# A change to a kernel

A Trainium2 kernel in Tile. Each change is traced through the code before it is run; then its result is given, and at the end why.

## The inputs

From the reference program:

~~~python
D_MODEL = 1024
BATCH = 1
SEQ = 1024
DEPTH = 2
N_A_LAYERS = DEPTH // 2
N_B_LAYERS = DEPTH - N_A_LAYERS
D_FF = 4 * D_MODEL
A_HEADS = 4
A_QK_DIM = D_MODEL // (2 * A_HEADS)
A_V_DIM = D_MODEL // A_HEADS
A_CHUNK = 64
A_Q_COLS = A_HEADS * A_QK_DIM
A_V_COLS = A_HEADS * A_V_DIM
A_IN_COLS = 2 * A_Q_COLS + 2 * A_V_COLS + 2 * A_HEADS
B_HEADS = 8
B_HEAD_DIM = D_MODEL // (2 * B_HEADS)
B_V_DIM = 2 * B_HEAD_DIM
B_Q_COLS = B_HEADS * 2 * B_HEAD_DIM
B_K_COLS = B_HEADS * 2 * B_HEAD_DIM
B_KV_COLS = B_K_COLS + B_HEADS * B_V_DIM
Q_BLOCK = 128
ROPE_THETA = 500000.0
ROPE_DIM = B_HEAD_DIM // 4
NORM_EPS = 1e-6
SUBLN_EPS = 1e-5
kernel_name = "yoco_mlstm_diffattn_hybrid"
~~~

The reference program's inputs, by name, type and shape:

~~~text
x: float32 [1, 1024, 1024]
c: float32 [1, 1024]
positions: int32 [1, 1024]
ada_w: float32 [2, 1024, 6144]
ada_b: float32 [2, 6144]
norm_mix_g: float32 [2, 1024]
norm_mlp_g: float32 [2, 1024]
mlp_w_up: float32 [2, 1024, 4096]
mlp_w_down: float32 [2, 4096, 1024]
mlstm_w_in: float32 [1, 1024, 3080]
mlstm_b_gates: float32 [1, 2, 4]
mlstm_head_g: float32 [1, 1024]
mlstm_w_out: float32 [1, 1024, 1024]
kv_norm_g: float32 [1024]
kv_ada_w: float32 [1024, 2048]
kv_ada_b: float32 [2048]
kv_w: float32 [1024, 2048]
diff_w_q: float32 [1, 1024, 1024]
diff_lambda: float32 [1, 4, 64]
diff_subln_g: float32 [1, 128]
diff_w_out: float32 [1, 1024, 1024]
final_norm_g: float32 [1024]
~~~

## The kernel

This version passes the check below. Parts that the changes do not touch are left out, as marked.

~~~python
import math
from contextlib import ExitStack
import concourse.bass as bass
import concourse.tile as tile
from concourse import mybir
from concourse._compat import with_exitstack
F32 = mybir.dt.float32
F32R = mybir.dt.float32r
I32 = mybir.dt.int32
AF = mybir.ActivationFunctionType
ALU = mybir.AluOpType
AX = mybir.AxisListType
PSUM = bass.MemoryType.PSUM
DRAM = bass.MemoryType.DRAM
P = 128
T = 1024
D = 1024
NB = D // P
HT = 512
# ... lines 20 to 22 left out
BH, BD, BV = 8, 64, 128
FFG = (6, 6, 5, 5, 5, 5)
LN_EXP = "natural_log_exp_and_others"
NG = 2 * AH
EPS = 1e-6
SUB_EPS = 1e-5
LAM_INIT = 0.8 - 0.6 * math.exp(-0.3 * (2 - 1))
BIG = 1e30
V_ADAB, V_KVB, V_NMIX, V_NMLP, V_KVN, V_FIN, V_HEAD, V_SUB, V_FREQ = 0, 96, 112, 128, 144, 152, 160, 168, 169
# ... lines 32 to 38 stand in the diff
    cp = ctx.enter_context(tc.tile_pool(name="cp", bufs=1))
    rawp = ctx.enter_context(tc.tile_pool(name="rawp", bufs=3))
    wp = ctx.enter_context(tc.tile_pool(name="wp", bufs=3))
    dr = ctx.enter_context(tc.tile_pool(name="dr", bufs=1, space=DRAM))
    pools = {}
    def gps():
        return pools["g"].tile([P, HT], F32, tag="g", name="gps")
    def nps():
        return pools["n"].tile([P, HT], F32, tag="n", name="nps")
    def ctile(shape, name, dt=F32):
# ... lines 49 to 62 stand in the diff
    epsc = ctile([P, 1], "epsc")
    dve.memset(epsc, EPS)
    yh = ctile([P, 2, NB, HT], "yh", F32R)
    yl = ctile([P, 2, NB, HT], "yl", F32R)
# ... lines 67 to 73 stand in the diff
    kdr = dr.tile([2, 2 * BH, BD, T], F32, tag="kdr", name="kdr")
    qdr = dr.tile([2 * BH, 2, BD, T], F32, tag="qdr", name="qdr")
    vdr = dr.tile([2, BH, P, NC, BV], F32, tag="vdr", name="vdr")
    def silu(dst, src, tmp):
        act.activation(tmp, src, AF.Sigmoid)
        dve.tensor_tensor(out=dst, in0=src, in1=tmp, op=ALU.mult)
    stmp = rawp.tile([P, D], F32, tag="raw", name="stmp")
# ... lines 81 to 90 stand in the diff
        ang = rp.tile([P, w], F32, tag="ang", name="ang")
        cos = rp.tile([P, w], F32, tag="cos", name="cos")
        sin = rp.tile([P, w], F32, tag="sin", name="sin")
        dve.tensor_copy(out=ang, in_=pi)
        dve.tensor_scalar(out=ang, in0=ang, scalar1=vc[:, V_FREQ:V_FREQ + 1], scalar2=None, op0=ALU.mult)
        MAGIC = 12582912.0
        dve.tensor_scalar(out=cos, in0=ang, scalar1=float(1.0 / (2 * math.pi)), scalar2=None, op0=ALU.mult)
        dve.tensor_scalar(out=cos, in0=cos, scalar1=MAGIC, scalar2=None, op0=ALU.add)
# ... lines 99 to 102 left out
        for cc in (c1, c2, c3):
            dve.scalar_tensor_tensor(ang, cos, -cc, ang, ALU.mult, ALU.add)
        lim = 3.1415925
        dve.tensor_scalar(out=ang, in0=ang, scalar1=lim, scalar2=-lim, op0=ALU.min, op1=ALU.max)
        act.activation(sin, ang, AF.Sin)
        dve.scalar_tensor_tensor(ang, ang, -1.0, ang, ALU.mult, ALU.max)
        dve.tensor_scalar(out=ang, in0=ang, scalar1=-1.0, scalar2=math.pi / 2, op0=ALU.mult, op1=ALU.add)
        last = act.activation(cos, ang, AF.Sin)
        for j, t in enumerate((cos, sin)):
# ... lines 112 to 125 stand in the diff
        for _ in range(k):
            if pend:
                n = pend.pop(0)
                ada_tile(n)
                if n % 8 == 7:
                    ada_bias(n)
    def mcol(l, which, nb):
        return mod[:, l * 48 + which * 8 + nb:l * 48 + which * 8 + nb + 1]
    def scale_cols(slot, sc0, g0):
        dve.scalar_tensor_tensor(acol[:, slot, :], mod[:, sc0:sc0 + 8], 1.0, vc[:, g0:g0 + 8], ALU.add, ALU.mult)
    def split(ph, pl, src):
        act.copy(out=ph, in_=src)
        dve.tensor_tensor(out=pl, in0=src, in1=f32(ph), op=ALU.subtract)
    def wload(src, shape, nbg=1):
        r = rawp.tile(shape, F32, tag="raw", name="wraw")
        sp.dma_start(out=r, in_=src)
        h = wp.tile(shape, F32R, tag="wh", name="wh")
        l = wp.tile(shape, F32R, tag="wl", name="wl")
        split(h, l, r)
        bgwork(nbg)
        return h, l
    def mm3(ps, wh, wl, a, b, first, last):
# ... lines 148 to 177 stand in the diff
            half, o = tb // 4, (tb % 4) * P
            for k in range(NB):
                wh, wl = ws[k // 4]
                a, b = yh[:, half, k, o:o + P], yl[:, half, k, o:o + P]
                pe.matmul(ps, lhsT=a, rhs=wh[:, k % 4], start=k == 0, stop=False)
# ... lines 183 to 188 stand in the diff
        else:
# ... lines 190 to 198 stand in the diff
        act.activation(r, ps, AF.Ln, bias=epsc, scale=1.0 / D)
        act.activation(r, r, AF.Exp, scale=-0.5)
        act.activation(q, r, AF.Square)
        dve.tensor_scalar(out=v, in0=ps, scalar1=1.0 / D, scalar2=EPS, op0=ALU.mult, op1=ALU.add)
        dve.scalar_tensor_tensor(v, q, -0.5, v, ALU.mult, ALU.mult)
        dve.scalar_tensor_tensor(r, v, 1.5, r, ALU.add, ALU.mult)
        return r
    def modulate1(np_, xt, rb, half, k, a, b, on_act=False):
        z = np_.tile([P, HT], F32, tag="s", name="z")
        dve.tensor_tensor(out=z, in0=xt[:, half, k], in1=rb, op=ALU.mult)
        act.activation(yh[:, half, k], z, AF.Identity, bias=b, scale=a)
        if on_act:
            act.activation(z, z, AF.Identity, bias=b, scale=a)
        else:
            dve.tensor_scalar(out=z, in0=z, scalar1=a, scalar2=b, op0=ALU.mult, op1=ALU.add)
        dve.tensor_tensor(out=yl[:, half, k], in0=z, in1=f32(yh[:, half, k]), op=ALU.subtract)
    def modulate(np_, xt, rb, half, slot, shift):
        for k in range(NB):
            modulate1(np_, xt, rb, half, k, acol[:, slot, k:k + 1], shift(k))
    def rstd_small(lp2, d1, n):
# ... lines 219 to 221 left out
        act.activation(r, r, AF.Exp, scale=-0.5)
        dve.tensor_tensor(out=w2, in0=r, in1=r, op=ALU.mult)
        dve.scalar_tensor_tensor(w2, w2, -0.5, d1, ALU.mult, ALU.mult)
        dve.scalar_tensor_tensor(r, w2, 1.5, r, ALU.add, ALU.mult)
        return r
    def load_x(xt, src):
        for half in range(2):
            for k in range(0, NB, 4):
                sp.dma_start(out=xt[:, half, k:k + 4], in_=src[:, half, k:k + 4])
# ... lines 231 to 236 stand in the diff
    kT = mp.tile([P, AH, T], F32, tag="kT", name="kT")
# ... lines 238 to 277 stand in the diff
                if nb < AH:
# ... lines 279 to 289 stand in the diff
        def v_out(h):
            off = NG if h == 0 else 0
            def f(tb, ps):
                act.copy(out=va[:, tb, h, 0:DV], in_=ps[:, off:])
                if h == 0:
                    dve.tensor_tensor(out=gt[:, tb], in0=ps[:, 0:NG], in1=bgt, op=ALU.add)
            return f
        token_major(w_v0, DV + NG, v_out(0))
# ... lines 298 to 303 left out
        act.activation(t0, t0, AF.Exp, scale=-1.0)
# ... lines 305 to 330 left out
        lp2 = ph.enter_context(tc.tile_pool(name="lp2", bufs=2))
        ps = pm.tile([P, HT], F32, tag="mb", name="mps")
        for j, (sel, src) in enumerate(((C_TRI, lf), (C_LO, lf), (C_HI, lf), (C_LAST, m))):
# ... lines 334 to 345 left out
        act.activation(em, m, AF.Exp, scale=-1.0)
        def recurrence(h):
            C = None
            for half in range(2):
# ... lines 350 to 357 left out
                qs = lp2.tile([P, 4, P], F32, tag="qs", name="qs")
# ... lines 359 to 372 left out
                kw = lp2.tile([P, 4, P], F32, tag="kw", name="kw")
# ... lines 374 to 398 left out
                dve.scalar_tensor_tensor(d1, d1, EPS, d1, ALU.mult, ALU.mult)
                dve.scalar_tensor_tensor(d1, ss, 1.0 / DV, d1, ALU.mult, ALU.add)
                dve.tensor_scalar(out=d1, in0=d1, scalar1=1e-37, scalar2=None, op0=ALU.max)
                r = rstd_small(lp2, d1, 4)
                dve.tensor_tensor(out=va[:, chs, h, 0:DV], in0=va[:, chs, h, 0:DV],
# ... lines 404 to 410 stand in the diff
            recurrence(h)
            if h + 1 < AH:
                token_major(w_v[h], DV, v_out(h + 1))
        gemm([w_o[n] for n in range(8)], NB, yhk, ylk, o_out)
    mps.close()
    def residual(np_, xt, gcol, norm):
        def f(g, half, pss):
            for i, ps in enumerate(pss):
                nb = g + i
                dve.scalar_tensor_tensor(xt[:, half, nb], ps, gcol(nb), xt[:, half, nb], ALU.mult, ALU.add)
# ... lines 421 to 431 stand in the diff
            hl = hp.tile([P, 2, max(FFG), HT], F32R, tag="hl", name="hl")
            f0, d0 = 0, 0
            for gi, n in enumerate(FFG):
                def up_out(g, half, pss):
                    for i, ps in enumerate(pss):
                        j = g + i
                        r = np_.tile([P, HT], F32, tag="s", name="r")
                        act.activation(r, ps, AF.Relu)
                        act.activation(hh[:, half, j], r, AF.Square)
# ... lines 441 to 446 stand in the diff
                    d0 += P * P * n
                last = gi == len(FFG) - 1
# ... lines 449 to 455 stand in the diff
        np_ = ph.enter_context(tc.tile_pool(name="np" + name, bufs=4))
        pools["g"] = ph.enter_context(tc.tile_pool(name="pg" + name, bufs=4, space=PSUM))
        pools["n"] = ph.enter_context(tc.tile_pool(name="pn" + name, bufs=3, space=PSUM))
# ... lines 459 to 488 stand in the diff
        return
    rps = ExitStack()
    scr = rps.enter_context(tc.tile_pool(name="scr", bufs=2, side="right"))
    cos = scr.tile([P, T], F32, tag="cos", name="cos", bufs=1)
    sin = scr.tile([P, T], F32, tag="sin", name="sin", bufs=1)
    for j, t in enumerate((cos, sin)):
        sp.dma_start(out=t, in_=tdr[j].partition_broadcast(16))
    def rope_out(dst, scale):
        def f(g, half, pss):
            tsl = slice(half * HT, half * HT + HT)
            def store(nb, src, sc):
                h = scr.tile([P, HT], F32R, tag="sh", name="sh")
                l = scr.tile([P, HT], F32R, tag="sl", name="sl")
                if sc != 1.0:
                    act.mul(out=h, in_=src, mul=sc)
                    dve.scalar_tensor_tensor(l, src, sc, f32(h), ALU.mult, ALU.subtract)
                else:
                    split(h, l, src)
                for s, t in ((0, h), (1, l)):
                    sp.dma_start(out=dst(s)[:, nb * 8:nb * 8 + 8, tsl], in_=f32(t))
            if g == 0:
                a, b = pss
                r1 = scr.tile([P, HT], F32, tag="r1", name="r1", bufs=1)
                r2 = scr.tile([P, HT], F32, tag="r2", name="r2", bufs=1)
                t = scr.tile([P, HT], F32, tag="t", name="t", bufs=1)
                dve.tensor_tensor(out=r1, in0=a, in1=cos[:, tsl], op=ALU.mult)
                dve.tensor_tensor(out=t, in0=b, in1=sin[:, tsl], op=ALU.mult)
                dve.tensor_tensor(out=r1, in0=r1, in1=t, op=ALU.subtract)
                dve.tensor_tensor(out=r2, in0=b, in1=cos[:, tsl], op=ALU.mult)
                dve.tensor_tensor(out=t, in0=a, in1=sin[:, tsl], op=ALU.mult)
                dve.tensor_tensor(out=r2, in0=r2, in1=t, op=ALU.add)
                store(0, r1, scale)
                store(1, r2, scale)
            else:
                for i, ps in enumerate(pss):
                    store(g + i, ps, scale)
        return f
    def v_store(cc):
        def f(tb, ps):
            h = scr.tile([P, 2, BV], F32R, tag="sh", name="vh")
            l = scr.tile([P, 2, BV], F32R, tag="sl", name="vl")
            split(h, l, ps.rearrange("p (h v) -> p h v", h=2))
            for s, t in ((0, h), (1, l)):
                for j in range(2):
# ... lines 533 to 551 stand in the diff
    gsub = ctile([P, 1], "gsub")
    with ExitStack() as ph:
        lamp = ph.enter_context(tc.tile_pool(name="lamp", bufs=1))
        lpt = lamp.tile([P, 4, BD], F32, tag="lpt", name="lpt")
        sp.dma_start(out=lpt, in_=lp.partition_broadcast(P))
        lam = lamp.tile([P, 2], F32, tag="lam", name="lam")
        for j in range(2):
            dve.tensor_tensor_reduce(lpt[:, 2 * j], lpt[:, 2 * j], lpt[:, 2 * j + 1], 1.0, 0.0, ALU.mult, ALU.add,
                                     lam[:, j:j + 1])
        act.activation(lam, lam, AF.Exp)
# ... lines 562 to 570 stand in the diff
                a = kp.tile([P, kl], F32R, tag=f"ka{f}", name="ka")
                b = kp.tile([P, kl], F32R, tag=f"kb{f}", name="kb")
                q = kp.tile([P, HT], F32R, tag=f"q{f}", name="q")
                sp.dma_start(out=f32(q), in_=qdr[g, :, :, half * HT:half * HT + HT].rearrange("s d t -> (s d) t"))
                for s, t in ((0, a), (1, b)):
                    for dup in range(2):
                        sp.dma_start(out=f32(t[dup * BD:dup * BD + BD]), in_=kdr[s, g, :, 0:kl])
                ka.append(a)
                kb.append(b)
                qs.append(q)
            vh = kp.tile([P, kl // P, BV], F32R, tag="vh", name="vh", bufs=1)
# ... lines 582 to 629 stand in the diff
            act.activation(sq, ops, AF.Square)
            ps = pt.tile([P, HT], F32, tag="tp", name="sps", bufs=2)
            for qb in range(4):
                pe.matmul(ps[:, qb * 2:qb * 2 + 2], lhsT=sq[:, qb * P:qb * P + P], rhs=one[:, 0:2],
                          start=True, stop=True)
            v = ap_.tile([P, 4], F32, tag="v", name="v")
            dve.scalar_tensor_tensor(v, ls[:, 0], SUB_EPS, ls[:, 0], ALU.mult, ALU.mult)
            dve.scalar_tensor_tensor(v, ps[:, 0:8].rearrange("p (q w) -> p q w", w=2)[:, :, 0], 1.0 / BV, v,
                                     ALU.mult, ALU.add)
            r = rstd_small(ap_, v, 4)
            ps = pt.tile([P, HT], F32, tag="tp", name="rps", bufs=2)
            for qb in range(4):
# ... lines 642 to 647 stand in the diff
            ap_ = ph.enter_context(tc.tile_pool(name=f"ap{half}", bufs=2))
# ... lines 649 to 657 stand in the diff
                    for i, ps in enumerate(pss):
                        nb = g + i
                        s = ap_.tile([P, HT], F32, tag="xs", name="xs")
                        sp.dma_start(out=s, in_=xdr[:, hf, nb])
                        dve.scalar_tensor_tensor(s, ps, mcol(1, 2, nb), s, ALU.mult, ALU.add)
                        sp.dma_start(out=xdr[:, hf, nb], in_=s)
                        if nb == 0:
                            act.activation(acc[hf], s, AF.Square)
                        else:
# ... lines 667 to 687 stand in the diff
    f = np.float32
    o = {}
    def cont(v):
        return np.ascontiguousarray(v)
    def station(w):
        n = w.shape[1] // P
        return cont(w.reshape(NB, P, n, P).transpose(2, 1, 0, 3))
    def moving(w, cols):
        n = w.shape[1] // cols
        return cont(w.reshape(2, 4, P, n, cols).transpose(3, 0, 2, 1, 4))
    def col(v):
# ... lines 699 to 705 stand in the diff
    cst = np.zeros((P, 8, P), f)
    cst[:, C_ID] = np.eye(P)
    cst[:, C_TRI] = np.where((s >= 64) & (s <= t), 1.0, 0.0) - np.where((s < 64) & (t < s), 1.0, 0.0)
    cst[:, C_LO] = s < 64
    cst[:, C_HI] = s >= 64
    cst[:, C_LAST] = s == P - 1
    cst[:, C_ONE] = 1.0
    cst[:, C_CAUS] = np.where(s <= t, 0.0, BIG)
    cst[:, C_NEG] = np.where(t <= s, 0.0, -BIG)
    o["cst"] = cst
    freq = np.power(f(500000.0), -np.arange(0, 16, 2, dtype=f) / f(16), dtype=f)
    freq[6:] = np.nextafter(freq[6:], f(0))
    vec = [col(a["ada_b"].reshape(-1)), col(a["kv_ada_b"]), col(a["norm_mix_g"].reshape(-1)),
           col(a["norm_mlp_g"].reshape(-1)), col(a["kv_norm_g"]), col(a["final_norm_g"]),
           col(a["mlstm_head_g"][0]), col(a["diff_subln_g"][0]), freq[i // 16][:, None]]
    o["vec"] = cont(np.concatenate(vec, axis=1))
# ... lines 722 to 729 stand in the diff
    o["w_v"] = moving(w[:, 1280:2048], DV)
    o["w_o"] = station(w[:, 2048:3072])
    o["w_mo"] = station(a["mlstm_w_out"][0])
    def rotated(w):
        return w.reshape(D, 2 * BH, 8, 8).transpose(0, 2, 1, 3).reshape(D, D)
    kw = a["kv_w"]
    o["w_kv"] = station(rotated(kw[:, 0:1024]))
    o["w_vb"] = moving(kw[:, 1024:], 256)
    o["w_q"] = station(rotated(a["diff_w_q"][0]))
    o["w_do"] = station(a["diff_w_out"][0])
    o["w_up"] = np.stack([station(a["mlp_w_up"][l]) for l in range(2)])
    dn = []
    for l in range(2):
        r, parts = 0, []
        for n in FFG:
            g = a["mlp_w_down"][l][r * P:(r + n) * P].reshape(n, P, NB, P).transpose(2, 1, 0, 3)
            parts.append(g.reshape(-1))
            r += n
# ... lines 748 to 754 stand in the diff
    import numpy as np
    import concourse.bacc as _bacc
    from concourse.bass_utils import run_bass_kernel_spmd as _run
    laid = _layout(inputs)
    nc = _bacc.Bacc("TRN2", target_bir_lowering=False, num_devices=1)
    arrays, args = {}, []
    for name in _INS:
        v = np.ascontiguousarray(laid[name])
        arrays[f"in_{name}_dram"] = v
        args.append(nc.dram_tensor(f"in_{name}_dram", v.shape, mybir.dt.from_np(v.dtype), kind="ExternalInput").ap())
    args.append(nc.dram_tensor("out_0_dram", _OUT, F32, kind="ExternalOutput").ap())
# ... lines 766 to 770 left out
~~~

## The check

Each version is built for the chip and then run in the instruction-level simulator with its race detector on. The run must end, and the outputs must be finite and agree with the reference within bounds. A version can fail by a data race, a semaphore race, a deadlock, NaN or inf, wrong values, a read of memory that it has not written, or a refusal by the build. The simulator fills memory that was never written with NaN and refuses most reads of bytes that still belong to an earlier tile. Tile gives a tile its slot at its first write; tiles of one tag take their slots in the order in which the code first writes them, while other ready work may be reordered; a deadlock over slots is found when the kernel is built. The race detector takes semaphore waits and drains, with what follows from them, as order. Queue order serves between TensorE's matmuls and transposes, except in the row-tile case below; on another engine it does not order a compute instruction's write after an earlier compute instruction's read, whatever the distance. It also counts as data races, when nothing orders them, two engines on one PSUM bank and 32-partition quadrant, reads included; two matmuls from different row tiles of one tiling mode into one bank and quadrant; and two Pool instructions in which different Q7 cores both read or both write the same 16 partitions, the cores being counted from each operand's start partition. A wait on an engine's compute instruction covers its earlier compute instructions. Most reads of SBUF or PSUM bytes last written under another tensor's name are refused, padding included.

## Change 1, to the kernel above

~~~diff
--- before.py
+++ after.py
@@ -32,7 +32,7 @@
 NVEC = 170
 C_ID, C_TRI, C_LO, C_HI, C_LAST, C_ONE, C_CAUS, C_NEG = range(8)
 @with_exitstack
-def tile_yoco(ctx: ExitStack, tc: tile.TileContext, x, c, ccol, pos, cst, vec, bg, lp, ada, ada_s,
+def tile_yoco(ctx: ExitStack, tc: tile.TileContext, x, c, pos, cst, vec, bg, lp, ada,
               w_in, w_v0, w_v, w_o, w_mo, w_kv, w_vb, w_q, w_do, w_up, w_dn, out, stop=None):
     nc = tc.nc
     pe, act, dve, sp = nc.tensor, nc.scalar, nc.vector, nc.sync
@@ -49,14 +49,11 @@
         return cp.tile(shape, dt, tag=name, name=name)
     def f32(ap):
         return ap.bitcast(F32)
-    cc_ = ctile([P, NB], "ccol")
-    sp.dma_start(out=cc_, in_=ccol)
     sil = ctile([P, D], "sil")
     sp.dma_start(out=sil, in_=c.partition_broadcast(P))
     vc = ctile([P, NVEC], "vc")
     sp.dma_start(out=vc, in_=vec)
     cs = ctile([P, 8, P], "cs")
-    sp.dma_start(out=cs, in_=cst)
     ident, one = cs[:, C_ID], cs[:, C_ONE]
     identr = ctile([P, P], "identr", F32R)
     negr = ctile([P, P], "negr", F32R)
@@ -67,7 +64,6 @@
     acc = [ctile([P, HT], f"acc{h}") for h in range(2)]
     mod = ctile([P, 112], "mod")
     acol = ctile([P, 5, NB], "acol")
-    sc2 = ctile([P, NB, 2], "sc2")
     tdr = dr.tile([2, 8, T], F32, tag="tdr", name="tdr")
     osig = dr.tile([NB, P, 2, HT], F32, tag="osig", name="osig")
     xdr = dr.tile([P, 2, NB, HT], F32, tag="xdr", name="xdr")
@@ -81,10 +77,6 @@
     silu(sil, sil, stmp)
     with ExitStack() as ph:
         rp = ph.enter_context(tc.tile_pool(name="rp", bufs=1))
-        ct = rp.tile([P, NB], F32, tag="ct", name="ct")
-        silu(cc_, cc_, ct)
-        for j in range(2):
-            dve.tensor_copy(out=sc2[:, :, j], in_=cc_)
         w = T // 16
         pi = rp.tile([P, w], I32, tag="pi", name="pi")
         sp.dma_start(out=pi, in_=pos.rearrange("(c t) -> c t", t=w).partition_broadcast(8))
@@ -112,14 +104,12 @@
             sp.dma_start(out=tdr[j].rearrange("f (c t) -> (f c) t", t=w), in_=t)
     with tc.issue_after(last.ins):
         act.preload_act_table_set(LN_EXP)
-    act.copy(out=identr, in_=ident)
-    act.copy(out=negr, in_=cs[:, C_NEG])
     def ada_bias(n):
         dve.tensor_tensor(out=mod[:, n - 7:n + 1], in0=mod[:, n - 7:n + 1],
                           in1=vc[:, V_ADAB + n - 7:V_ADAB + n + 1], op=ALU.add)
     def ada_tile(n):
         r = rawp.tile([P, D], F32, tag="raw", name="adar")
-        sp.dma_start(out=r, in_=ada[n - 4])
+        sp.dma_start(out=r, in_=ada[n])
         dve.tensor_tensor_reduce(r, r, sil, 1.0, 0.0, ALU.mult, ALU.add, mod[:, n:n + 1])
     pend = [n for n in range(16, 48)] + [n for n in range(96, 112)] + [n for n in range(48, 96)]
     def bgwork(k=1):
@@ -148,30 +138,35 @@
         pe.matmul(ps, lhsT=wh, rhs=a, start=first, stop=False)
         pe.matmul(ps, lhsT=wh, rhs=b, start=False, stop=False)
         pe.matmul(ps, lhsT=wl, rhs=a, start=False, stop=last)
-    def gemm(srcs, nk, ah, al, consume, nbg=1, halves=(0, 1), width=2, merged=False):
-        for g in range(0, len(srcs), width):
-            n = min(width, len(srcs) - g)
-            ws = [wload(srcs[g + i], [P, nk, P], nbg) for i in range(n)]
-            if merged and g == 0:
-                pss = {h: [gps() for _ in range(n)] for h in halves}
+    def gemm_steps(srcs, nk, ah, al, consume, nbg=1, halves=(0, 1), width=2, merged=False, hooks=None, pre=None):
+        groups = [list(range(g, min(g + width, len(srcs)))) for g in range(0, len(srcs), width)]
+        def load(g):
+            return [wload(srcs[i], [P, nk, P], nbg) for i in g]
+        nxt = pre or load(groups[0])
+        for gi, g in enumerate(groups):
+            ws, n = nxt, len(g)
+            if hooks and gi in hooks:
+                hooks[gi]()
+            passes = [halves] if merged and gi == 0 else [(h,) for h in halves]
+            for pi, hs in enumerate(passes):
+                pss = {h: [gps() for _ in range(n)] for h in hs}
                 for k in range(nk):
-                    for h in halves:
+                    for h in hs:
                         for i in range(n):
                             mm3(pss[h][i], ws[i][0][:, k], ws[i][1][:, k], ah(h, k), al(h, k), k == 0, k == nk - 1)
-                for h in halves:
-                    consume(g, h, pss[h])
-                continue
-            for h in halves:
-                pss = [gps() for _ in range(n)]
-                for k in range(nk):
-                    for i in range(n):
-                        mm3(pss[i], ws[i][0][:, k], ws[i][1][:, k], ah(h, k), al(h, k), k == 0, k == nk - 1)
-                consume(g, h, pss)
+                    if k == 0 and pi == 0 and gi + 1 < len(groups):
+                        nxt = load(groups[gi + 1])
+                    yield
+                for h in hs:
+                    consume(g[0], h, pss[h])
+    def gemm(*args, **kw):
+        for _ in gemm_steps(*args, **kw):
+            pass
     def yhk(half, k):
         return yh[:, half, k]
     def ylk(half, k):
         return yl[:, half, k]
-    def token_major(src, w, consume, nbg=1):
+    def token_major(src, w, consume, nbg=1, hook=None):
         ws = [wload(src[j], [P, 4, w], nbg) for j in range(2)]
         for tb in range(NC):
             ps = gps()[:, :w]
@@ -183,6 +178,8 @@
                 pe.matmul(ps, lhsT=a, rhs=wl[:, k % 4], start=False, stop=False)
                 pe.matmul(ps, lhsT=b, rhs=wh[:, k % 4], start=False, stop=k == NB - 1)
             consume(tb, ps)
+            if tb == 3 and hook:
+                hook()
     def sumsq(np_, src, half, first):
         if first:
             act.activation(acc[half], src, AF.Square)
@@ -190,9 +187,10 @@
             s = np_.tile([P, HT], F32, tag="s", name="sq")
             act.activation(s, src, AF.Square)
             dve.tensor_tensor(out=acc[half], in0=acc[half], in1=s, op=ALU.add)
-    def rstd_of(np_, half):
-        ps = nps()
-        pe.matmul(ps, lhsT=one, rhs=acc[half], start=True, stop=True)
+    def rstd_of(np_, half, ps=None):
+        if ps is None:
+            ps = nps()
+            pe.matmul(ps, lhsT=one, rhs=acc[half], start=True, stop=True)
         v = np_.tile([P, HT], F32, tag="s", name="nv")
         q = np_.tile([P, HT], F32, tag="s", name="nq")
         r = np_.tile([P, HT], F32, tag=f"rb{half}", name="rb", bufs=1)
@@ -231,6 +229,46 @@
     def finish(xt):
         for half in range(2):
             sp.dma_start(out=out[:, half], in_=xt[:, half])
+    start = ExitStack()
+    xp = start.enter_context(tc.tile_pool(name="xp", bufs=1, side="right"))
+    np_ = start.enter_context(tc.tile_pool(name="np0", bufs=4, side="right"))
+    pools["g"] = start.enter_context(tc.tile_pool(name="pg0", bufs=4, space=PSUM))
+    pools["n"] = start.enter_context(tc.tile_pool(name="pn0", bufs=2, space=PSUM))
+    xt = xp.tile([P, 2, NB, HT], F32, tag="x", name="x")
+    with ExitStack() as ph:
+        ap0 = ph.enter_context(tc.tile_pool(name="ap0", bufs=8))
+        def ada_pair(k):
+            for n in (k, 8 + k):
+                r = ap0.tile([P, D], F32, tag="r", name="adar")
+                sp.dma_start(out=r, in_=ada[n])
+                dve.tensor_tensor_reduce(r, r, sil, 1.0, 0.0, ALU.mult, ALU.add, mod[:, n:n + 1])
+            dve.tensor_tensor(out=mod[:, k:k + 9:8], in0=mod[:, k:k + 9:8],
+                              in1=vc[:, V_ADAB + k:V_ADAB + k + 9:8], op=ALU.add)
+            dve.scalar_tensor_tensor(acol[:, 0, k:k + 1], mod[:, 8 + k:9 + k], 1.0, vc[:, V_NMIX + k:V_NMIX + k + 1],
+                                     ALU.add, ALU.mult)
+        def norm0(half):
+            ps = nps()
+            for k in range(NB):
+                q = np_.tile([P, HT], F32, tag="s", name="sq")
+                act.activation(q, xt[:, half, k], AF.Square)
+                pe.matmul(ps, lhsT=one, rhs=q, start=k == 0, stop=k == NB - 1)
+            return rstd_of(np_, half, ps)
+        for k in range(3):
+            ada_pair(k)
+        for k in range(0, NB, 4):
+            sp.dma_start(out=xt[:, 0, k:k + 4], in_=x[:, 0, k:k + 4])
+        sp.dma_start(out=cs, in_=cst)
+        pre = [wload(w_in[n], [P, NB, P], 0) for n in range(2)]
+        for k in range(0, NB, 4):
+            sp.dma_start(out=xt[:, 1, k:k + 4], in_=x[:, 1, k:k + 4])
+        act.copy(out=identr, in_=ident)
+        act.copy(out=negr, in_=cs[:, C_NEG])
+        rbs = [norm0(0), norm0(1)]
+        for k in range(NB):
+            if k >= 3:
+                ada_pair(k)
+            for half in range(2):
+                modulate1(np_, xt, rbs[half], half, k, acol[:, 0, k:k + 1], mod[:, k:k + 1], True)
     mps = ExitStack()
     mp = mps.enter_context(tc.tile_pool(name="mp", bufs=1))
     qT = mp.tile([P, AH, T], F32, tag="qT", name="qT")
@@ -238,40 +276,7 @@
     gt = mp.tile([P, NC, NG], F32, tag="gt", name="gt")
     bgt = mp.tile([P, NG], F32, tag="bgt", name="bgt")
     sp.dma_start(out=bgt, in_=bg.partition_broadcast(P))
-    with ExitStack() as ph1:
-        xp = ph1.enter_context(tc.tile_pool(name="xp", bufs=1, side="right"))
-        np_ = ph1.enter_context(tc.tile_pool(name="np0", bufs=4, side="right"))
-        pools["g"] = ph1.enter_context(tc.tile_pool(name="pg0", bufs=4, space=PSUM))
-        pools["n"] = ph1.enter_context(tc.tile_pool(name="pn0", bufs=2, space=PSUM))
-        xt = xp.tile([P, 2, NB, HT], F32, tag="x", name="x")
-        load_x(xt, x)
-        rbs = []
-        for half in range(2):
-            for k in range(NB):
-                sumsq(np_, xt[:, half, k], half, k == 0)
-            rbs.append(rstd_of(np_, half))
-        for k in range(NB):
-            if k % 2 == 0:
-                r = rawp.tile([P, NB, P], F32, tag="raw", name="adas")
-                sp.dma_start(out=r, in_=ada_s[k // 2])
-                ps = nps()
-                for j in range(NB):
-                    pe.matmul(ps[:, 0:2], lhsT=r[:, j], rhs=sc2[:, j], start=j == 0, stop=j == NB - 1)
-                dve.tensor_tensor(out=mod[:, k:k + 1], in0=ps[:, 0:1], in1=vc[:, V_ADAB + k:V_ADAB + k + 1], op=ALU.add)
-            else:
-                r = rawp.tile([P, D], F32, tag="raw", name="adar")
-                sp.dma_start(out=r, in_=ada[k // 2])
-                dve.tensor_tensor_reduce(r, r, sil, 1.0, 0.0, ALU.mult, ALU.add, mod[:, k:k + 1])
-                dve.tensor_tensor(out=mod[:, k:k + 1], in0=mod[:, k:k + 1], in1=vc[:, V_ADAB + k:V_ADAB + k + 1],
-                                  op=ALU.add)
-            r = rawp.tile([P, D], F32, tag="raw", name="adar")
-            sp.dma_start(out=r, in_=ada[4 + k])
-            dve.tensor_tensor_reduce(r, r, sil, 1.0, 0.0, ALU.mult, ALU.add, mod[:, 8 + k:9 + k])
-            a = acol[:, 0, k:k + 1]
-            dve.tensor_tensor(out=a, in0=mod[:, 8 + k:9 + k], in1=vc[:, V_ADAB + 8 + k:V_ADAB + 9 + k], op=ALU.add)
-            dve.scalar_tensor_tensor(a, a, 1.0, vc[:, V_NMIX + k:V_NMIX + k + 1], ALU.add, ALU.mult)
-            for half in range(2):
-                modulate1(np_, xt, rbs[half], half, k, a, mod[:, k:k + 1], True)
+    with start:
         def qk_out(g, half, pss):
             for i, ps in enumerate(pss):
                 nb = g + i
@@ -279,11 +284,12 @@
                     act.copy(out=qT[:, nb, half * HT:half * HT + HT], in_=ps)
                 else:
                     act.mul(out=kT[:, nb - AH, half * HT:half * HT + HT], in_=ps, mul=float(DK ** -0.5))
-        gemm([w_in[n] for n in range(8)], NB, yhk, ylk, qk_out, merged=True)
+        gemm([w_in[n] for n in range(8)], NB, yhk, ylk, qk_out, merged=True, pre=pre)
     vps = ExitStack()
     vp = vps.enter_context(tc.tile_pool(name="vp", bufs=1, side="right"))
     va = vp.tile([P, NC, AH, VW], F32, tag="va", name="va")
     dve.memset(va[:, :, :, DV:], 1.0)
+    gp = vps.enter_context(tc.tile_pool(name="gp", bufs=3, side="right"))
     with ExitStack() as ph:
         pools["g"] = ph.enter_context(tc.tile_pool(name="pg1", bufs=3, space=PSUM))
         pm = ph.enter_context(tc.tile_pool(name="pm", bufs=1, space=PSUM))
@@ -404,7 +410,7 @@
                                   in1=r.unsqueeze(2).to_broadcast([P, 4, DV]), op=ALU.mult)
         def o_out(g, half, pss):
             for i, ps in enumerate(pss):
-                s = lp2.tile([P, HT], F32, tag="os", name="os", bufs=3)
+                s = lp2.tile([P, HT], F32, tag="os", name="os")
                 act.copy(out=s, in_=ps)
                 sp.dma_start(out=osig[g + i, :, half], in_=s)
         for h in range(AH):
@@ -421,11 +427,13 @@
                 if norm:
                     sumsq(np_, xt[:, half, nb], half, nb == 0)
         return f
-    def mlp(np_, l, xt, slot, nbg):
-        scale_cols(slot, l * 48 + 32, V_NMLP + 8 * l)
-        for half in range(2):
+    def mlp_norm(np_, l, xt, slot, half=0):
+        def f():
             rb = rstd_of(np_, half)
             modulate(np_, xt, rb, half, slot, lambda k: mcol(l, 3, k))
+        return f
+    def mlp(np_, l, xt, slot, nbg, hook, before=None):
+        mlp_norm(np_, l, xt, slot, 1)()
         with ExitStack() as ph:
             hp = ph.enter_context(tc.tile_pool(name=f"hp{l}", bufs=1))
             hh = hp.tile([P, 2, max(FFG), HT], F32R, tag="hh", name="hh")
@@ -441,6 +449,8 @@
                         dve.tensor_tensor(out=r, in0=r, in1=r, op=ALU.mult)
                         dve.tensor_tensor(out=hl[:, half, j], in0=r, in1=f32(hh[:, half, j]), op=ALU.subtract)
                 gemm([w_up[l, f0 + j] for j in range(n)], NB, yhk, ylk, up_out, nbg if gi else 2 * nbg)
+                if gi == len(FFG) - 1 and before:
+                    before()
                 srcs = []
                 for nb in range(NB):
                     srcs.append(w_dn[l, d0:d0 + P * P * n].rearrange("(p k c) -> p k c", p=P, k=n))
@@ -449,7 +459,7 @@
                 res = residual(np_, xt, lambda nb: mcol(l, 5, nb), last)
                 for halves in (((0,), (1,)) if last else ((0, 1),)):
                     gemm(srcs, n, lambda half, k: hh[:, half, k], lambda half, k: hl[:, half, k], res,
-                         0 if last else nbg, halves)
+                         0 if last else nbg, halves, hooks={2: hook} if hook and halves == (1,) else None)
                 f0 += n
     def resident(ph, name):
         xp = ph.enter_context(tc.tile_pool(name="xp" + name, bufs=1))
@@ -459,30 +469,45 @@
         return xp.tile([P, 2, NB, HT], F32, tag="x", name="x"), np_
     l0 = ExitStack()
     xt, np_ = resident(l0, "1")
-    load_x(xt, x)
-    with ExitStack() as ph:
-        gp = ph.enter_context(tc.tile_pool(name="gp", bufs=3))
-        for half in range(2):
-            for vb in range(NB):
-                og = gp.tile([P, HT], F32, tag="og", name="og")
-                sp.dma_start(out=og, in_=osig[vb, :, half])
-                last = act.activation(og, og, AF.Sigmoid)
-                ps = nps()
-                h, v0 = vb // 2, (vb % 2) * P
-                for q in range(4):
-                    pe.transpose(ps[:, q * P:(q + 1) * P], va[:, half * 4 + q, h, v0:v0 + P], ident)
-                dve.scalar_tensor_tensor(og, ps, vc[:, V_HEAD + vb:V_HEAD + vb + 1], og, ALU.mult, ALU.mult)
-                split(yh[:, half, vb], yl[:, half, vb], og)
-            if half == 1:
+    def gated(half):
+        for vb in range(NB):
+            og = gp.tile([P, HT], F32, tag="og", name="og")
+            sp.dma_start(out=og, in_=osig[vb, :, half])
+            last = act.activation(og, og, AF.Sigmoid)
+            ps = nps()
+            h, v0 = vb // 2, (vb % 2) * P
+            for q in range(4):
+                pe.transpose(ps[:, q * P:(q + 1) * P], va[:, half * 4 + q, h, v0:v0 + P], ident)
+            dve.scalar_tensor_tensor(og, ps, vc[:, V_HEAD + vb:V_HEAD + vb + 1], og, ALU.mult, ALU.mult)
+            split(yh[:, half, vb], yl[:, half, vb], og)
+            if half == 1 and vb == NB - 1:
                 with tc.issue_after(last.ins):
                     act.preload_act_table_set(LN_EXP)
-            gemm([w_mo[n] for n in range(8)], NB, yhk, ylk, residual(np_, xt, lambda nb: mcol(0, 2, nb), True), 0, (half,))
+    def project0(half, hooks):
+        gemm([w_mo[n] for n in range(8)], NB, yhk, ylk, residual(np_, xt, lambda nb: mcol(0, 2, nb), True), 0, (half,),
+             hooks=hooks)
+    gated(0)
+    load_x(xt, x)
+    project0(0, {1: lambda: gated(1)})
+    if stop != 1:
+        scale_cols(1, 32, V_NMLP)
+        norm1 = mlp_norm(np_, 0, xt, 1)
+    project0(1, {2: norm1} if stop != 1 else None)
     vps.close()
     if stop == 1:
         finish(xt)
         l0.close()
         return
-    mlp(np_, 0, xt, 1, 1)
+    kvn = {}
+    def kv_norm(half):
+        def f():
+            kvn[half] = rstd_of(np_, half)
+            modulate(np_, xt, kvn[half], half, 2, lambda k: mod[:, 96 + k:97 + k])
+            sp.dma_start(out=xdr[:, half], in_=xt[:, half])
+        return f
+    if stop != 2:
+        l0hook = kv_norm(0)
+    mlp(np_, 0, xt, 1, 1, l0hook if stop != 2 else None, lambda: scale_cols(2, 104, V_KVN))
     if stop == 2:
         finish(xt)
         l0.close()
@@ -533,19 +558,14 @@
                     sp.dma_start(out=vdr[s, 2 * cc + j, :, tb], in_=f32(t[:, j]))
         return f
     q_out = rope_out(lambda s: qdr[:, s], float(BD ** -0.5))
-    scale_cols(2, 104, V_KVN)
     scale_cols(3, 48 + 8, V_NMIX + 8)
-    rbs = []
-    for half in range(2):
-        rbs.append(rstd_of(np_, half))
-        modulate(np_, xt, rbs[half], half, 2, lambda k: mod[:, 96 + k:97 + k])
-    for half in range(2):
-        sp.dma_start(out=xdr[:, half], in_=xt[:, half])
+    kv_norm(1)()
     gemm([w_kv[n] for n in range(8)], NB, yhk, ylk, rope_out(lambda s: kdr[s], 1.0))
+    def q_norm(half):
+        modulate(np_, xt, kvn[half], half, 3, lambda k: mcol(1, 0, k))
     for cc in range(4):
-        token_major(w_vb[cc], 256, v_store(cc))
-    for half in range(2):
-        modulate(np_, xt, rbs[half], half, 3, lambda k: mcol(1, 0, k))
+        token_major(w_vb[cc], 256, v_store(cc), hook=(lambda: q_norm(0)) if cc == 3 else None)
+    q_norm(1)
     gemm([w_q[n] for n in range(8)], NB, yhk, ylk, q_out, 1, (0,))
     l0.close()
     nlam = ctile([P, 1], "nlam")
@@ -562,9 +582,10 @@
         dve.tensor_tensor(out=nlam, in0=lam[:, 1:2], in1=lam[:, 0:1], op=ALU.subtract)
         dve.tensor_scalar(out=nlam, in0=nlam, scalar1=-LAM_INIT, scalar2=None, op0=ALU.add)
         dve.tensor_scalar(out=gsub, in0=vc[:, V_SUB:V_SUB + 1], scalar1=1.0 - LAM_INIT, scalar2=None, op0=ALU.mult)
-    def attention(half, kp, ap_, psc, pt):
+    def attention(half, kp, ap_, psc, pt, filler, rate):
         kl = HT * (half + 1)
-        for h in range(BH):
+        heads, units = {}, {}
+        def load(h):
             ka, kb, qs = [], [], []
             for f in range(2):
                 g = 2 * h + f
@@ -582,48 +603,59 @@
             vl = kp.tile([P, kl // P, BV], F32R, tag="vl", name="vl", bufs=1)
             sp.dma_start(out=f32(vh), in_=vdr[0, h, :, 0:kl // P])
             sp.dma_start(out=f32(vl), in_=vdr[1, h, :, 0:kl // P])
-            ops = pt.tile([P, HT], F32, tag="av", name="ops", bufs=1)
-            ls = ap_.tile([P, 2, 4], F32, tag="ls", name="ls")
-            for pr in range(2):
+            heads[h] = dict(ka=ka, kb=kb, qs=qs, vh=vh, vl=vl)
+        def scores(h, qb):
+            H = heads[h]
+            n = half * 4 + qb + 1
+            if qb == 0:
+                H["ls"] = ap_.tile([P, 2, 4], F32, tag="ls", name="ls")
+            ls, pp = H["ls"], []
+            for f in range(2):
+                ps = psc.tile([P, kl], F32, tag="sc", name="sc")
+                lq = H["qs"][f][:, qb * P:qb * P + P]
+                for k0 in range(0, n * P, HT):
+                    k1 = min(n * P, k0 + HT)
+                    last = k1 == n * P
+                    pe.matmul(ps[:, k0:k1], lhsT=lq, rhs=H["ka"][f][:, k0:k1], start=True, stop=False)
+                    pe.matmul(ps[:, k0:k1], lhsT=lq, rhs=H["kb"][f][:, k0:k1], start=False, stop=not last)
+                pe.matmul(ps[:, n * P - P:n * P], lhsT=identr, rhs=negr, start=False, stop=True)
+                mx = ap_.tile([P, 1], F32, tag="mx", name="mx", bufs=4)
+                dve.tensor_reduce(out=mx, in_=ps[:, 0:n * P], axis=AX.X, op=ALU.max, negate=True)
+                pf = ap_.tile([P, kl], F32, tag=f"p{f}", name="pf")
+                act.activation(pf[:, 0:n * P], ps[:, 0:n * P], AF.Exp, bias=mx, accum_out=ls[:, f, qb:qb + 1])
+                pp.append(pf)
+            units[h, qb] = pp
+        def combine(h, qb):
+            H = heads[h]
+            n, pr, qi = half * 4 + qb + 1, qb // 2, qb % 2
+            if qi == 0:
                 nk = half * 4 + pr * 2 + 2
-                ath = ap_.tile([P, nk, 256], F32R, tag="ath", name="ath", bufs=1)
-                atl = ap_.tile([P, nk, 256], F32R, tag="atl", name="atl", bufs=1)
-                for qi in range(2):
-                    qb = pr * 2 + qi
-                    n = half * 4 + qb + 1
-                    pp = []
-                    for f in range(2):
-                        ps = psc.tile([P, kl], F32, tag="sc", name="sc")
-                        lq = qs[f][:, qb * P:qb * P + P]
-                        for k0 in range(0, n * P, HT):
-                            k1 = min(n * P, k0 + HT)
-                            last = k1 == n * P
-                            pe.matmul(ps[:, k0:k1], lhsT=lq, rhs=ka[f][:, k0:k1], start=True, stop=False)
-                            pe.matmul(ps[:, k0:k1], lhsT=lq, rhs=kb[f][:, k0:k1], start=False, stop=not last)
-                        pe.matmul(ps[:, n * P - P:n * P], lhsT=identr, rhs=negr, start=False, stop=True)
-                        mx = ap_.tile([P, 1], F32, tag="mx", name="mx", bufs=4)
-                        dve.tensor_reduce(out=mx, in_=ps[:, 0:n * P], axis=AX.X, op=ALU.max, negate=True)
-                        pf = ap_.tile([P, kl], F32, tag=f"p{f}", name="pf")
-                        act.activation(pf[:, 0:n * P], ps[:, 0:n * P], AF.Exp, bias=mx,
-                                       accum_out=ls[:, f, qb:qb + 1])
-                        pp.append(pf)
-                    cc = ap_.tile([P, 1], F32, tag="cc", name="cc", bufs=4)
-                    dve.reciprocal(cc, ls[:, 1, qb:qb + 1])
-                    dve.scalar_tensor_tensor(cc, ls[:, 0, qb:qb + 1], nlam, cc, ALU.mult, ALU.mult)
-                    dve.scalar_tensor_tensor(pp[0][:, 0:n * P], pp[1][:, 0:n * P], cc, pp[0][:, 0:n * P],
-                                             ALU.mult, ALU.add)
-                    for k0 in range(0, n, 4):
-                        k1 = min(n, k0 + 4)
-                        ps = pt.tile([P, 4, P], F32, tag="tp", name="tps", bufs=2)
-                        for k in range(k0, k1):
-                            pe.transpose(ps[:, k - k0], pp[0][:, k * P:k * P + P], ident)
-                        split(ath[:, k0:k1, qi * P:qi * P + P], atl[:, k0:k1, qi * P:qi * P + P], ps[:, 0:k1 - k0])
-                for k in range(nk):
-                    c0 = 128 if k == nk - 1 else 0
-                    o = ops[:, pr * 256 + c0:pr * 256 + 256]
-                    pe.matmul(o, lhsT=vh[:, k], rhs=ath[:, k, c0:], start=k == 0, stop=False)
-                    pe.matmul(o, lhsT=vl[:, k], rhs=ath[:, k, c0:], start=False, stop=False)
-                    pe.matmul(o, lhsT=vh[:, k], rhs=atl[:, k, c0:], start=False, stop=k == nk - 1)
+                H["ath"] = ap_.tile([P, nk, 256], F32R, tag="ath", name="ath", bufs=1)
+                H["atl"] = ap_.tile([P, nk, 256], F32R, tag="atl", name="atl", bufs=1)
+            p0, p1 = units.pop((h, qb))
+            ls, ath, atl = H["ls"], H["ath"], H["atl"]
+            cc = ap_.tile([P, 1], F32, tag="cc", name="cc", bufs=4)
+            dve.reciprocal(cc, ls[:, 1, qb:qb + 1])
+            dve.scalar_tensor_tensor(cc, ls[:, 0, qb:qb + 1], nlam, cc, ALU.mult, ALU.mult)
+            dve.scalar_tensor_tensor(p0[:, 0:n * P], p1[:, 0:n * P], cc, p0[:, 0:n * P], ALU.mult, ALU.add)
+            for k0 in range(0, n, 4):
+                k1 = min(n, k0 + 4)
+                ps = pt.tile([P, 4, P], F32, tag="tp", name="tps", bufs=2)
+                for k in range(k0, k1):
+                    pe.transpose(ps[:, k - k0], p0[:, k * P:k * P + P], ident)
+                split(ath[:, k0:k1, qi * P:qi * P + P], atl[:, k0:k1, qi * P:qi * P + P], ps[:, 0:k1 - k0])
+        def values(h, pr):
+            H = heads[h]
+            nk = half * 4 + pr * 2 + 2
+            if pr == 0:
+                H["o"] = pt.tile([P, HT], F32, tag="av", name="ops", bufs=1)
+            for k in range(nk):
+                c0 = 128 if k == nk - 1 else 0
+                o = H["o"][:, pr * 256 + c0:pr * 256 + 256]
+                mm3(o, H["vh"][:, k], H["vl"][:, k], H["ath"][:, k, c0:], H["atl"][:, k, c0:], k == 0, k == nk - 1)
+        def subnorm(h):
+            H = heads[h]
+            ops, ls = H["o"], H["ls"]
             o32 = ap_.tile([P, HT], F32, tag="o32", name="o32", bufs=1)
             act.copy(out=o32, in_=ops)
             sq = ap_.tile([P, HT], F32, tag="sq", name="sq", bufs=1)
@@ -642,6 +674,23 @@
                 pe.transpose(ps[:, qb * P:qb * P + P], r[:, qb:qb + 1].to_broadcast([P, P]), ident)
             dve.scalar_tensor_tensor(o32, o32, gsub, ps, ALU.mult, ALU.mult)
             split(yh[:, half, h], yl[:, half, h], o32)
+        seq = [(h, qb) for h in range(BH) for qb in range(4)]
+        load(0)
+        scores(0, 0)
+        for i, (h, qb) in enumerate(seq):
+            if qb == 1 and h + 1 < BH:
+                load(h + 1)
+            if i + 1 < len(seq):
+                scores(*seq[i + 1])
+            combine(h, qb)
+            if qb % 2:
+                values(h, qb // 2)
+            if qb == 3:
+                subnorm(h)
+            for _ in range(rate):
+                next(filler, None)
+        for _ in filler:
+            pass
     for half in range(2):
         with ExitStack() as ph:
             kp = ph.enter_context(tc.tile_pool(name=f"kp{half}", bufs=2))
@@ -649,9 +698,8 @@
             psc = ph.enter_context(tc.tile_pool(name=f"psc{half}", bufs=3 - half, space=PSUM))
             pt = ph.enter_context(tc.tile_pool(name=f"pt{half}", bufs=1, space=PSUM))
             pools["g"] = ph.enter_context(tc.tile_pool(name=f"pf{half}", bufs=2 - half, space=PSUM))
-            attention(half, kp, ap_, psc, pt)
             if half == 0:
-                gemm([w_q[n] for n in range(8)], NB, yhk, ylk, q_out, 1, (1,))
+                attention(0, kp, ap_, psc, pt, gemm_steps([w_q[n] for n in range(8)], NB, yhk, ylk, q_out, 1, (1,)), 1)
                 rps.close()
             else:
                 def stream(g, hf, pss):
@@ -667,21 +715,25 @@
                             sq = ap_.tile([P, HT], F32, tag="sq", name="sq", bufs=1)
                             act.activation(sq, s, AF.Square)
                             dve.tensor_tensor(out=acc[hf], in0=acc[hf], in1=sq, op=ALU.add)
-                gemm([w_do[n] for n in range(8)], NB, yhk, ylk, stream, 1, (0,), 1)
+                attention(1, kp, ap_, psc, pt,
+                          gemm_steps([w_do[n] for n in range(8)], NB, yhk, ylk, stream, 1, (0,), 1), 2)
     with ExitStack() as ph:
         xt, np_ = resident(ph, "2")
         load_x(xt, xdr)
-        gemm([w_do[n] for n in range(8)], NB, yhk, ylk, residual(np_, xt, lambda nb: mcol(1, 2, nb), True), 0, (1,))
+        scale_cols(4, 48 + 32, V_NMLP + 8)
+        gemm([w_do[n] for n in range(8)], NB, yhk, ylk, residual(np_, xt, lambda nb: mcol(1, 2, nb), True), 0, (1,),
+             hooks={1: mlp_norm(np_, 1, xt, 4)} if stop != 3 else None)
         if stop == 3:
             finish(xt)
             return
-        mlp(np_, 1, xt, 4, 0)
-        for half in range(2):
+        def final(half):
             rb = rstd_of(np_, half)
             for k in range(NB):
                 dve.scalar_tensor_tensor(xt[:, half, k], xt[:, half, k], vc[:, V_FIN + k:V_FIN + k + 1], rb,
                                          ALU.mult, ALU.mult)
                 sp.dma_start(out=out[:, half, k], in_=xt[:, half, k])
+        mlp(np_, 1, xt, 4, 0, lambda: final(0))
+        final(1)
 def _layout(inputs):
     import numpy as np
     a = {k: np.asarray(v) for k, v in inputs.items()}
@@ -699,7 +751,6 @@
         return v.reshape(-1, P).T
     o["x"] = cont(a["x"][0].reshape(2, HT, NB, P).transpose(3, 0, 2, 1))
     o["c"] = cont(a["c"][0])
-    o["ccol"] = cont(a["c"][0].reshape(NB, P).T)
     o["pos"] = cont(a["positions"][0])
     i = np.arange(P)
     s, t = i[:, None], i[None, :]
@@ -722,8 +773,7 @@
     o["bg"] = cont(a["mlstm_b_gates"][0].reshape(-1))
     o["lp"] = cont(a["diff_lambda"][0])
     aw = np.concatenate([a["ada_w"][0].T, a["ada_w"][1].T, a["kv_ada_w"].T], axis=0).reshape(112, P, D)
-    o["ada"] = cont(np.concatenate([aw[1:8:2], aw[8:]], axis=0))
-    o["ada_s"] = cont(station(a["ada_w"][0][:, 0:1024])[0::2])
+    o["ada"] = cont(aw)
     w = a["mlstm_w_in"][0]
     o["w_in"] = station(w[:, 0:1024])
     o["w_v0"] = moving(np.concatenate([w[:, 3072:3080], w[:, 1024:1280]], axis=1), DV + NG)[0]
@@ -748,7 +798,7 @@
         dn.append(np.concatenate(parts))
     o["w_dn"] = np.stack(dn)
     return o
-_INS = ["x", "c", "ccol", "pos", "cst", "vec", "bg", "lp", "ada", "ada_s", "w_in", "w_v0", "w_v", "w_o", "w_mo", "w_kv", "w_vb",
+_INS = ["x", "c", "pos", "cst", "vec", "bg", "lp", "ada", "w_in", "w_v0", "w_v", "w_o", "w_mo", "w_kv", "w_vb",
         "w_q", "w_do", "w_up", "w_dn"]
 _OUT = (P, 2, NB, HT)
 def kernel(**inputs):
~~~

### Trace

1. The diff, in order.
 - Signature, `_layout` and `_INS` drop `ccol` and `ada_s`; `ada` becomes all 112 rows.
 - `cst` is loaded later; `identr` and `negr` are copied later.
 - `ada_tile` reads `ada[n]`.
 - `gemm` becomes the generator `gemm_steps`: next weights are fetched after k = 0, with `hooks` and `pre`.
 - `token_major` gains `hook`; `rstd_of` takes a given `ps`.
 - Start block: pools `xp`, `np0`, `pg0`, `pn0`, `ap0`; `ada_pair`, `norm0`; `pre` weights with `nbg` 0.
 - `gp` moves to the right side; tag `os` goes from 3 to 2 buffers.
 - `mlp` splits into `mlp_norm` plus hooks; `gated`, `project0`, `kv_norm` and `q_norm` move work earlier.
 - Attention is split into `load`, `scores`, `combine`, `values` and `subnorm`, with a filler gemm.
 - The last block hooks `mlp_norm` and `final`.

2. Inputs. `aw` has (112, P, D), and `ada[n]` for n in 0..111 fits. The old array put aw[8] at index 4, so `ada[n - 4]` at n = 16 was aw[12 + 4] = aw[16]; the new index reads the same row. `_INS` and the signature agree name by name: `x, c, pos, cst, vec, bg, lp, ada, w_in`. This closes.

3. Start block. Does `norm0` read `one` before `cst` lands? `sp.dma_start(out=cs, in_=cst)` stands in the code before `norm0`, and `identr`, `negr` follow it; Tile tracks those reads. `norm0` runs eight matmuls into one bank, k = 0 with start and k = 7 with stop. `ada_pair(k)` for k = 0, 1, 2 and later 3..7 writes columns k and 8 + k, then adds `vc` at the same stride through `k:k + 9:8`, two columns. The last, k = 7, is 7:16:8, columns 7 and 15. Each column is written before `modulate1` reads it. PSUM: 4 + 2 banks. It closes.

4. Prefetch against slots. Width 2 keeps `ws[0]` and `ws[1]`; `load(groups[gi + 1])` wants two more of tag `wh` with `bufs=3`. Can this lock? The first new tile takes slot 3; the second waits for the matmuls on `ws[0]`. Those need PSUM slots and `consume`, neither of which takes a `wh`, `wl` or new raw tile. The waiting raw tile holds one of three raw slots, so background `adar` tiles still pass. The second new tile proceeds after the last matmul on `ws[0]`, so no cycle.

5. Attention slots. `load(h + 1)` at qb = 1 writes `vh` with `bufs=1` while `values(h, 1)` is still ahead in the code. That DMA waits for `values(h, 1)`, which needs only head h's tiles. `scores(h + 1, 0)` needs `ka`, `kb`, `q` from two-buffer tags. Two `p0`/`p1` pairs live at once, with two slots each. PSUM at half 0: 3 `sc` + 1 `av` + 2 `tp` + 2 `g` = 8; at half 1: 2 × 2 + 3 + 1 = 8. No cycle is found.

6. Filler. Half 0: 4 groups × 8 yields = 32 against 32 units at rate 1; half 1: 64 against 32 × 2. The drain loop runs the last `consume`. The half 0 filler reads `yh[:, 1]` while `subnorm` writes `yh[:, 0, h]`; half 1 is the mirror. They do not overlap, and `qdr` half 1 is written before `attention(1)` is traced.

7. Moved reads of `mod`. Who writes columns 32..39 before `scale_cols(1, 32, V_NMLP)`? `pend` begins 16, 17, ..., and each `wload` pops `nbg` entries through `bgwork`. Before the change: `w_in` 8, `w_v0` 2, `w_v[0..2]` 3 × 2 = 6, `w_o` 8, total 24. That reaches n = 39, with `ada_bias(39)` fired, exactly what `scale_cols(1, 32)` needs; `w_mo` passes 0.

8. After the change: `pre = [wload(w_in[n], [P, NB, P], 0) for n in range(2)]` pops none. `nxt = pre or load(groups[0])` skips the first load, so `w_in` pops 2 × 3 = 6. Then 2 + 6 + 8 = 16, total 22. First trip: n = 16; bias fires at 23 and 31; last: n = 37. `project0(0)` calls `gemm` with `nbg` 0, so nothing is added before `scale_cols(1, 32, V_NMLP)`.

9. That call reads `mod[:, 32:40]`. Columns 32..37 are written without their bias; columns 38 and 39 have no writer earlier in the code. `ada_pair` wrote only 0..15, and `mod` is a `bufs=1` tile with no memset in view. The next pops come in `mlp`, after this read. Could a later write serve? Tile orders accesses by traced order, so the later `tensor_tensor_reduce` into column 38 goes after the read.

10. Could unseen lines pop two more? The recurrence body is partly left out, and a `bgwork()` there would alter the count. The printed calls give exactly 24 before, matching the first need, so nothing printed suggests it.

11. Remaining reads: `norm1` uses 24..31, biased at n = 31. `residual` of `project0` uses 16..23. `mlp` group 0 pops 12, reaching n = 49, so 40..47 are ready. `kv_norm(0)` and `scale_cols(2, 104)` come after 22 + 38 + 40 = 100 pops, beyond the 96 entries. These close.

12. Forecast. The slot and ordering concerns close. The read of `mod` columns 38 and 39 is met on every schedule: by the printed lines nobody has written those bytes when the Vector instruction takes them. The missing bias on 32..37 ranks behind it. The expected failure is a read of memory never written; the open doubt is an unseen background call in the recurrence.

Verdict before the run: it reads memory that it has not written, or goes out of bounds (chance of passing: 27 in 100).

### Result

The version read memory that it had not written, or went out of bounds.

~~~text
RuntimeError: Attempt to read data for sbuf tensor mod_79 (id: 16) accessed memory that's partially uninitialized
~~~

## Trying a fix

Steps 8 and 9 found this fault: `mod_79` is the `mod` tile, and the 22 pops leave columns 38 and 39 unwritten at `scale_cols(1, 32, V_NMLP)`. The repair must supply two pops before that call; beside the `w_in` gemm they replace those lost with `pre`.

~~~diff
--- before.py
+++ after.py
@@ -285,4 +285,5 @@
                 else:
                     act.mul(out=kT[:, nb - AH, half * HT:half * HT + HT], in_=ps, mul=float(DK ** -0.5))
+        bgwork(2)
         gemm([w_in[n] for n in range(8)], NB, yhk, ylk, qk_out, merged=True, pre=pre)
     vps = ExitStack()
~~~

The two added pops make 24, so n = 39 is reached and its bias covers columns 32 to 39 before the read. The two background tiles use tag `raw` and take slots that earlier tiles of that tag free, after the `silu` multiply or a split, so no new slot cycle or space need appears. Later counts only grow. The risk is a second fault in the unsimulated later stages, such as the moved normalisations or the attention filler; their printed orders and slot counts appear to close. Chance of passing: 85 in 100.

The patched version passed the check.

The run confirms that two more pops remove the read of unwritten bytes, and that the rest of the change passes with them; it was not run on a chip. The patch cures the fault: the program now computes columns 38 and 39 before the read, and `ada_bias(39)` completes 32 to 37. It gives up no part of the change; two background tiles are only traced ahead of the `w_in` loop. The count there is still kept by hand.

## Why change 1 failed

The deciding rule comes from the code: a column of `mod` from 16 on is ready only when enough calls have popped `pend`, and `ada_bias` adds its bias only when the last column of its eight is popped. Nothing ties that count to the reader. Before the change the same count protected this read inside `mlp`.

A chip would be harmed: `acol` would be built from leftover bytes and from unbiased columns, giving wrong scales by the code's own arithmetic (not run).

The trace in hindsight. The forecast was right. Steps 7 to 9 decided it, and their counts hold. Step 11 is false in "reaching n = 49": 22 + 12 is 34 pops, and `pend` goes from 47 to 96, so the 34th entry is n = 97; its conclusion that 40 to 47 are ready holds. Step 10 rested on left-out recurrence lines; the message fits no extra pops there, though the patched version, with two added, would pass with or without them. The second fault of step 9, the missing bias on 32 to 37, is absent in the patched version, where `ada_bias(39)` runs in time. That version also completed with the slot plans of steps 4 and 5.

To carry over. When weight loads that also drive background work are moved into a prefetch with that work set to 0, recount the pops up to each later read of the background results, including the batch end that adds the bias.
